# A change to a kernel

A Trainium2 kernel in raw Bass. Each change is traced through the code before it is run; then its result is given, and at the end why.

## The inputs

From the reference program:

~~~python
D_MODEL = 2048
BATCH = 1
SEQ = 512
DEPTH = 1
DEC_BATCH = 8
DEC_SEQ = 8
PAST_LEN = 4096
PAGE_SIZE = 128
D_HEAD = 128
H_SB = 4
H_DSA = 6
KV_DSA = 2
H_NSA = 6
KV_NSA = 2
G_DSA = H_DSA // KV_DSA
G_NSA = H_NSA // KV_NSA
D_MIX = (H_SB + H_DSA + H_NSA) * D_HEAD
IDX_HEADS = 4
IDX_DIM = 64
DSA_TOPK = 256
CMP_BLOCK = 32
SLC_BLOCK = 64
SLC_TOPN = 16
WINDOW = 512
NUM_BUCKETS = 32
MAX_DISTANCE = 1024
Q_BLOCK = 128
EPS = 1e-6
NEG = -1e30
POS_PAD = 1 << 30
D_IN = sum(math.prod(s) for _, s in SPLITS)
QUERY_KEYS = ('sb_q', 'sb_g', 'dsa_q', 'dsa_g', 'idx_q', 'idx_w', 'nsa_q', 'nsa_g', 'nsa_bg')
kernel_name = 'hybrid_stickbreak_dsa_nsa_step'
_drawn_inputs = setup_inputs
def setup_inputs(seed: int = 0) -> dict:
    key = jax.random.key(seed)
    ks = jax.random.split(key, 18)
    n_pages = PAST_LEN // PAGE_SIZE
    n_pool = (DEC_BATCH * n_pages * 5) // 4
    win_keep = min(WINDOW, PAST_LEN)
    nrm = jax.random.normal
    f32 = jnp.float32
    page_table = jax.random.permutation(ks[7], n_pool)[:DEC_BATCH * n_pages].reshape(DEC_BATCH, n_pages).astype(jnp.int32)
    return {
        'x_prompt': nrm(ks[0], (BATCH, SEQ, D_MODEL), f32),
        'x_sample': nrm(ks[1], (DEC_BATCH, DEC_SEQ, D_MODEL), f32),
        'cache_sb_kv': nrm(ks[2], (DEPTH, n_pool, PAGE_SIZE, 2, H_SB, D_HEAD), f32),
        'cache_dsa_kv': nrm(ks[3], (DEPTH, n_pool, PAGE_SIZE, 2, KV_DSA, D_HEAD), f32),
        'cache_dsa_idx': nrm(ks[4], (DEPTH, n_pool, PAGE_SIZE, IDX_DIM), f32),
        'cache_nsa_kv': nrm(ks[5], (DEPTH, n_pool, PAGE_SIZE, 4, KV_NSA, D_HEAD), f32),
        'state_nsa_win': nrm(ks[6], (DEPTH, DEC_BATCH, win_keep, 2, KV_NSA, D_HEAD), f32),
        'page_table': page_table,
        'w_in': nrm(ks[8], (DEPTH, D_MODEL, D_IN), f32) * D_MODEL ** -0.5,
        'w_out': nrm(ks[9], (DEPTH, D_MIX, D_MODEL), f32) * D_MIX ** -0.5,
        'norm_pre': 1.0 + 0.1 * nrm(ks[10], (DEPTH, D_MODEL), f32),
        'norm_post': 1.0 + 0.1 * nrm(ks[11], (DEPTH, D_MODEL), f32),
        'cmp_pe': 0.5 * nrm(ks[12], (DEPTH, CMP_BLOCK, 2, KV_NSA, D_HEAD), f32),
        'cmp_w1': nrm(ks[13], (DEPTH, 2, KV_NSA, CMP_BLOCK * D_HEAD, D_HEAD), f32) * (CMP_BLOCK * D_HEAD) ** -0.5,
        'cmp_w2': nrm(ks[14], (DEPTH, 2, KV_NSA, D_HEAD, D_HEAD), f32) * D_HEAD ** -0.5,
        'rel_bias': 0.5 * nrm(ks[15], (NUM_BUCKETS, H_DSA + H_NSA), f32),
    }
def setup_inputs(seed=0):
    import zlib
    import numpy as np
    out = dict(_drawn_inputs(seed))
    spreads = {}
    factors = {}
    for name, (base, spread) in spreads.items():
        noise = np.random.default_rng([zlib.crc32(name.encode()), seed]).standard_normal(out[name].shape)
        drawn = base * np.exp(spread * noise) if base else spread * noise
        out[name] = __import__('jax').numpy.asarray(drawn.astype(out[name].dtype))
    for name, factor in factors.items():
        out[name] = (out[name] * factor).astype(out[name].dtype)
    return out
~~~

## The kernel

This version passes the check below. Parts that the changes do not touch are left out, as marked.

~~~python
import math
from contextlib import ExitStack
import numpy as np
import concourse.bass as bass
from concourse import mybir
F32 = mybir.dt.float32
BF16 = mybir.dt.bfloat16
F32R = mybir.dt.float32r
I32 = mybir.dt.int32
ALU = mybir.AluOpType
ACT = mybir.ActivationFunctionType
AX = mybir.AxisListType
P = 128
D = 2048
SEQ = 512
NB, NT = 8, 8
NS = NB * NT
PAST = 4096
NPG = PAST // P
KEYS = PAST + NT
DH = 128
# ... lines 22 to 24 left out
CMPB, SLCB = 32, 64
NC = PAST // CMPB
NSB = 65
TOPK_S, TOPK_P = 256, 128
# ... lines 29 to 31 left out
NEG = -1e30
GONE = -3e38
# ... lines 34 to 37 left out
CH = 512
NCH = PAST // CH
PPC = CH // P
# ... lines 41 to 44 left out
DMAX = PAST + NT - 1
LINE = DMAX + P
XW = SEQ + P
# ... lines 48 to 101 left out
class Scope:
# ... lines 103 to 105 left out
    def sb(self, name, shape, dt=F32):
        return self.ctx.enter_context(self.nc.sbuf_tensor(f"{self.tag}_{name}", shape, dt))
    def ps(self, name, shape, dt=F32):
        return self.ctx.enter_context(self.nc.psum_tensor(f"{self.tag}_{name}", shape, dt))
    def sem(self, name):
        self.sems.append(self.nc.alloc_semaphore(f"{self.tag}_{name}"))
# ... lines 112 to 119 left out
def setup_and_norm(nc, io, kept, h_hi, h_lo, h_s, w, w_in):
    with ExitStack() as ctx:
        s = Scope(nc, ctx, "norm")
        XB, TB = 3, 4
# ... lines 124 to 135 left out
        tp = [s.ps(f"tp{i}", [P, 4, P]) for i in range(TB)]
# ... lines 137 to 141 left out
        turned, hT_written, hi_made, lo_made = s.sem("turned"), s.sem("hT_written"), s.sem("hi_made"), s.sem("lo_made")
# ... lines 143 to 147 left out
        rows = [P, P, P, P, NS]
# ... lines 149 to 282 left out
def project_in(nc, io, h_hi, h_lo, h_s, w, w_in):
    with ExitStack() as ctx:
# ... lines 285 to 291 left out
        hi_made, lo_made, w_used, summed, copied = (s.sem(n) for n in ("hi_made", "lo_made", "w_used", "summed", "copied"))
# ... lines 293 to 296 left out
        rows = [P, P, P, P, NS]
# ... lines 298 to 407 left out
    kept.q_sb = keep.sb("q_sb", [P, NB, 4, 32])
    kept.q_dsa = keep.sb("q_dsa", [P, NB, 2, 32])
    kept.q_nsa = keep.sb("q_nsa", [P, NB, 2, 32])
    kept.q_idx = keep.sb("q_idx", [P, 2, NB, 32])
    kept.k_sb = keep.sb("k_sb", [P, 4, NS])
    kept.k_dsa = keep.sb("k_dsa", [P, 2, NS])
    kept.k_slc = keep.sb("k_slc", [P, 2, NS])
    kept.k_win = keep.sb("k_win", [P, 2, NS])
    kept.k_idx = keep.sb("k_idx", [64, NS])
    kept.w_idx = keep.sb("w_idx", [P, 2])
    kept.gates = keep.sb("gates", [P, 4, 3])
def page_numbers(nc, io, table, first, count, engine=mybir.EngineType.SP):
# ... lines 420 to 427 left out
def compress(nc, io, kept):
    with ExitStack() as ctx:
        s = Scope(nc, ctx, "cmp")
        RING = NCH
        HALVES = 2 * NB
        FEW = 32
        F0 = NC - FEW
        PB = SEQ // CMPB
# ... lines 436 to 442 left out
        rows = [s.sb(f"rows{i}", [P, PPC, 2, DH]) for i in range(RING)]
# ... lines 444 to 450 left out
        tp = [s.ps(f"tp{i}", [P, CH]) for i in range(4)]
# ... lines 452 to 461 left out
        turned, x_copied = s.sem("turned"), [s.sem(f"x_copied{p}") for p in range(2)]
# ... lines 463 to 480 left out
        def place(n):
# ... lines 482 to 492 left out
        def _(sp):
# ... lines 494 to 504 left out
            for k in range(HALVES):
# ... lines 506 to 524 left out
                elif k == 7:
                    first = DMAX - SEQ - (P - 1)
# ... lines 527 to 552 left out
        def _(pe):
            def turn(n):
                i, filled = place(n)
                pe.wait_ge(rows_in[i], 64 * filled)
                for a in range(2):
                    if n >= 2:
                        pe.wait_ge(x_copied[a], n - 1)
                    for p in range(PPC):
                        last = pe.transpose(tp[n % 2 * 2 + a][:, p * P:(p + 1) * P], rows[i][:, p, a, :], kept.ident)
                last.then_inc(turned, 1)
# ... lines 563 to 571 left out
            def few_turned(e):
                pe.wait_ge(few_copied, e + 1)
                own = slice(e * 2 * FEW, (e + 1) * 2 * FEW)
                pe.transpose(fewT[:, 2 * e:2 * e + 2, :].rearrange("p a c -> p (a c)"), few[own, :], kept.ident[own, own]).then_inc(hid_summed, 1)
            def outputs(n):
                blocks = PB if n < 2 else NC
# ... lines 578 to 631 left out
        def copy_unit(eng, n):
            own = 0 if eng is nc.vector else 1
            do = eng.copy if own else eng.tensor_copy
# ... lines 635 to 646 left out
        def _(dve):
            def activate(n):
                blocks = PB if n < 2 else NC
# ... lines 650 to 655 left out
            def few_out(e):
                own = slice(e * 2 * FEW, (e + 1) * 2 * FEW)
# ... lines 658 to 689 left out
        def _(act):
            act.preload_act_table_set("natural_log_exp_and_others")
            def exps(n):
                blocks = PB if n < 2 else NC
# ... lines 694 to 753 left out
def index_scores(nc, io, kept):
    with ExitStack() as ctx:
        s = Scope(nc, ctx, "idx")
        BUF, TB = 3, 4
        rows = [s.sb(f"rows{i}", [P, NB, PPC, 64]) for i in range(BUF)]
        kT = [s.sb(f"kT{b}", [P, 2, P]) for b in range(NB)]
        relu = [s.sb(f"relu{g}", [P, CH]) for g in range(2)]
        tp = [s.ps(f"tp{i}", [P, 2, P]) for i in range(TB)]
        sp_ = [s.ps(f"sc{g}", [P, CH]) for g in range(2)]
        total = s.ps("total", [NS, CH])
        rows_in = [[s.sem(f"rows_in{i}_{b}") for b in range(NB)] for i in range(BUF)]
        turned, copied, multiplied = s.sem("turned"), s.sem("copied"), s.sem("multiplied")
# ... lines 766 to 779 left out
        def _(pe):
            def turn(c, b):
                n = c * NB + b
                pe.wait_ge(rows_in[c % BUF][b], 64 * (c // BUF) + 64)
                if n >= TB:
                    pe.wait_ge(copied, n - TB + 1)
                for q in range(2):
                    last = pe.transpose(tp[n % TB][:, q, :], rows[c % BUF][:, b, 2 * q:2 * q + 2, :].rearrange("p a d -> p (a d)"), kept.ident)
                last.then_inc(turned, 1)
# ... lines 789 to 858 left out
def stream(nc, io, kept, tag, *, cache, col, proj_v, heads, per, q, k_new, select=None, dropped_keys=None, bias=None,
# ... lines 860 to 868 left out
    SLOTS = 2 if stick or nch == 1 else 4
    per_bank = CH // acc_w
    banks = groups // per_bank
    with ExitStack() as ctx:
        s = Scope(nc, ctx, tag)
        if stick:
            RING = 6
            k_ring = [s.sb(f"k_rows{i}", [P, PPC, width]) for i in range(RING)]
            v_rows = [s.sb(f"v_rows{i}", [P, per, PPC, width]) for i in range(SLOTS)]
        else:
            rows = [s.sb(f"rows{i}", [P, per, PPC, 2 * width]) for i in range(SLOTS)]
# ... lines 880 to 882 left out
        KTS = 8
        kT = [s.sb(f"kT{i}", [P, CH]) for i in range(KTS)]
        prob = [s.sb(f"prob{i}", [P, CH]) for i in range(2)]
        pT = [s.sb(f"pT{i}", [P, PPC, P]) for i in range(2)]
# ... lines 887 to 890 left out
        if stick:
            soft = [s.sb(f"soft{i}", [P, CH]) for i in range(2)]
            soft_new = s.sb("soft_new", [P, groups, NT])
        else:
# ... lines 895 to 897 left out
            sums = s.sb("sums", [P, groups, nch + 1])
            rcp = s.sb("rcp", [P, groups])
        tp = [s.ps(f"tp{i}", [P, CH]) for i in range(2)]
        sc = [s.ps(f"sc{i}", [P, CH]) for i in range(2)]
# ... lines 902 to 910 left out
        k_turned, kT_copied, scored, sc_read = s.sem("k_turned"), s.sem("kT_copied"), s.sem("scored"), s.sem("sc_read")
# ... lines 912 to 915 left out
        step_dve, step_act, acc_ready, acc_turned, out_done, shrunk = (
# ... lines 917 to 920 left out
        if rounds:
            top_step = s.sem("top_step")
# ... lines 923 to 930 left out
        def before(g, c):
# ... lines 932 to 945 left out
        def _(sp):
# ... lines 947 to 950 left out
            def rows_of(g):
                for c in range(nch):
# ... lines 953 to 957 left out
                    for b in range(per):
# ... lines 959 to 961 left out
                        else:
                            first = (c % 2 * per + b) * PPC
# ... lines 964 to 1007 left out
        def _(pe):
# ... lines 1009 to 1012 left out
            def turn(g, c, j):
                n = c + g * nch
                i, filled = slot(g, c)
                h, b = divmod(j, per)
                if stick:
                    m = n * per + b
                    here = k_ring[m % RING]
                    if h == 0:
                        pe.wait_ge(ring_in[m % RING], (m // RING + 1) * 64)
                else:
                    here = k_rows[i][:, b]
                    if h == 0:
                        pe.wait_ge(k_in[i][b], filled * 64)
                pe.wait_ge(kT_copied, n * items + j + 1)
                for p in range(PPC):
                    last = pe.transpose(tp[j % 2][:, p * P:(p + 1) * P], here[:, p, h * DH:(h + 1) * DH], kept.ident)
                last.then_inc(k_turned, 1)
            def score(g, c, h):
# ... lines 1031 to 1070 left out
            for g in range(groups):
                if select is not None:
                    pe.matmul(sc_new[:, g, :], select[:, g * P:(g + 1) * P], dropped_keys(None), start=True, stop=False, skip_group_check=True)
                for r, (b, own) in enumerate(strips):
                    gb = g * per + b
                    for h in range(heads) if own is None else (own,):
                        last = pe.matmul(sc_new[r * rise:(r + 1) * rise, g, :], q[:, gb, h, :], k_new[:, h, gb * NT:(gb + 1) * NT],
                                         start=(select is None and (not stick or h == 0)), stop=(not stick or h == heads - 1),
                                         skip_group_check=True, tile_position=(0, r * rise))
# ... lines 1080 to 1186 left out
        def _(dve):
# ... lines 1188 to 1267 left out
            def best(steps):
                for i in steps:
                    if i > rounds[0]:
                        dve.wait_ge(top_step, i - rounds[0])
                    if i % 2 == 0:
                        dve.max(kept.top8[:], kept.scores[:]).then_inc(top_step, 1)
                    else:
                        dve.match_replace(kept.scores[:], kept.top8[:], kept.scores[:], GONE).then_inc(top_step, 1)
            def share_of(g, c):
                n, total = g * nch + c, groups * nch
                first, count = rounds[0], len(rounds)
# ... lines 1279 to 1332 left out
            for g in range(groups):
                for h in range(heads):
                    i = g * heads + h if stick else g
                    rows = tp[i // 4][:, i % 4 * P:(i % 4 + 1) * P].rearrange("p (b r) -> p b r", b=per)
                    first = h * (n if stick else rise)
# ... lines 1338 to 1355 left out
def cmp_sample(nc, io, kept):
    with ExitStack() as ctx:
# ... lines 1358 to 1360 left out
        pT = s.sb("pT", [P, 4, P])
        nmax, sums, rcp = s.sb("nmax", [P, 4]), s.sb("sums", [P, 4]), s.sb("rcp", [P, 4])
        imp = s.sb("imp", [P, NSB])
        top8 = s.sb("top8", [P, 8])
        sc = s.ps("sc", [P, 4, NC])
        ip = s.ps("ip", [P, NC])
        tp = s.ps("tp", [P, 4, P])
        ov = s.ps("ov", [P, 4, P])
        scored, step, exped, normed, gate_done, imp_summed, turned, copied, out_summed, out_done = (
            s.sem(n) for n in ("scored", "step", "exped", "normed", "gate_done", "imp_summed", "turned",
                               "copied", "out_summed", "out_done"))
# ... lines 1372 to 1447 left out
def prompt_prepare(nc, io, kept, keep):
    kept.qT = keep.sb("qT", [P, 16, SEQ])
    kept.kT = keep.sb("kT", [P, 10, SEQ])
    kept.v = keep.sb("v", [P, 4, 10 * DH])
    kept.bias = keep.sb("bias", [P, HB, XW])
    kept.dropp = keep.sb("dropp", [P, 4, SEQ], BF16)
    kept.score = keep.sb("score", [P, 4, SEQ])
    kept.pgates = keep.sb("pgates", [P, 4, 18])
    kept.pmask = keep.sb("pmask", [P, C_END - C_PM])
    with ExitStack() as ctx:
        s = Scope(nc, ctx, "pp")
        rows = [s.sb(f"rows{i}", [P, 4, 2 * DH]) for i in range(3)]
# ... lines 1460 to 1466 left out
        tp = [s.ps(f"tp{i}", [P, SEQ]) for i in range(4)]
        gp = [s.ps(f"gp{i}", [P, SEQ]) for i in range(2)]
        sc = [s.ps(f"sc{i}", [P, SEQ]) for i in range(2)]
# ... lines 1470 to 1483 left out
        turned, copied_a, copied_d, gated, biased = s.sem("turned"), s.sem("copied_a"), s.sem("copied_d"), s.sem("gated"), s.sem("biased")
        scored, rectified, weighted, idx_copied = (s.sem("scored"), s.sem("rectified"), s.sem("weighted"), s.sem("idx_copied"))
# ... lines 1486 to 1491 left out
        def schedule(idx, turn, gate, score):
            u = 0
            for i, (kind, n) in enumerate(loads):
                for j in range(2):
# ... lines 1496 to 1500 left out
                    else:
                        gate(i, n + j)
                if kind == "turn" and u < len(idx_units):
                    score(u, *idx_units[u])
                    u += 1
            for n in (16, 17):
                gate(None, n)
            assert u == len(idx_units)
        @block.sync
        def _(sp):
            for i, (kind, n) in enumerate(loads):
                if i >= 3:
                    was, m = loads[i - 3]
                    sp.wait_ge({"idx": idx_turned, "turn": turned, "gate": gate_turned}[was], min(m + 2, 3) if was == "idx" else m + 2)
                width = DH if (kind, n) == ("idx", 2) else 2 * DH
                col = col_of[kind](n)
                sp.dma_start(rows[i % 3][:, :, 0:width], io.proj[0:SEQ, col:col + width].rearrange("(m p) n -> p m n", p=P)).then_inc(rows_in[i % 3], 16)
# ... lines 1518 to 1524 left out
        def _(pool):
            with nc.allow_non_contiguous_dma(reason="a few numbers per row"):
                pool.dma_start(iw[:], io.proj[0:SEQ, IDX_W:IDX_W + 4].rearrange("(m p) n -> p m n", p=P)).then_inc(small_in, 16)
                pool.dma_start(kept.pgates[:], io.proj[0:SEQ, NSA_BG:NSA_BG + 18].rearrange("(m p) n -> p m n", p=P)).then_inc(small_in, 16)
        @block.scalar
        def _(act):
            act.preload_act_table_set("natural_log_exp_and_others")
            act.dma_start(kept.pmask[:], io.consts[:, C_PM:C_END]).then_inc(mask_in, 16)
            src = bass.AP(io.lines.tensor, P - 1, [[HB * XL - 1, P], [XL, HB], [1, XW]])
            act.dma_start(kept.bias[:], src).then_inc(bias_in, 16)
# ... lines 1535 to 1538 left out
            def turn(i, n):
                if n % 2 == 0:
                    return
                act.wait_ge(turned, n + 1)
                if n < n_q:
                    act.activation(kept.qT[:, n, :], tp[n % 4][:], ACT.Copy, scale=SCALE).then_inc(copied_a, 1)
                else:
                    act.copy(kept.kT[:, n - n_q, :], tp[n % 4][:]).then_inc(copied_a, 1)
            def gate(i, n):
# ... lines 1548 to 1553 left out
                act.activation(t, t, ACT.Ln, bias=1.0).then_inc(sig_step, 1)
                act.wait_ge(sig_step, 2 * n + 2)
                act.activation(t, t, ACT.Exp, scale=-1.0).then_inc(sig_made, 1)
            def score(u, i, h):
                w = (i + 1) * P
                act.wait_ge(scored, u + 1)
                if u >= 2:
                    act.wait_ge(weighted, u - 1)
                act.activation(relu[u % 2][:, 0:w], sc[u % 2][:, 0:w], ACT.Relu).then_inc(rectified, 1)
            schedule(idx, turn, gate, score)
            act.wait_ge(small_in, 32)
            act.activation(kept.pgates[:], kept.pgates[:], ACT.Exp, scale=-1.0).then_inc(gated, 1)
        @block.tensor
        def _(pe):
            def tile(i, to, j):
                if j == 0:
                    pe.wait_ge(rows_in[i % 3], 16 * (i // 3 + 1))
                for m in range(4):
                    last = pe.transpose(to[:, m * P:(m + 1) * P], rows[i % 3][:, m, j * DH:(j + 1) * DH], kept.ident)
                return last
            def idx(i, n):
                tile(i, tp[n], n % 2).then_inc(idx_turned, 1)
            def turn(i, n):
                if n < 4:
                    pe.wait_ge(idx_copied, min(2 * n + 2, 5))
                else:
                    pe.wait_ge(copied_a if n % 2 else copied_d, (n - 4) // 2 + 1)
                tile(i, tp[n % 4], n % 2).then_inc(turned, 1)
            def gate(i, n):
# ... lines 1583 to 1586 left out
                else:
                    pe.wait_ge(gate_in, 48)
                    for k in range(8):
                        h = (n - 16) * 8 + k
                        last = pe.transpose(gp[n % 2][:, k * NS:(k + 1) * NS], gate_s[:, h * DH:(h + 1) * DH], kept.ident[0:NS, 0:NS])
                last.then_inc(gate_turned, 1)
            def score(u, i, h):
# ... lines 1594 to 1597 left out
                pe.matmul(sc[u % 2][:, 0:w], iq[:, h, i * P:(i + 1) * P], ik[:, 0:w], start=True, stop=True).then_inc(scored, 1)
            schedule(idx, turn, gate, score)
        @block.vector
        def _(dve):
            pm = kept.pmask[:, 0:XW]
            def idx(i, n):
                dve.wait_ge(idx_turned, n + 1)
                for half in range(2 if n < 2 else 1):
                    to = iq[:, 2 * n + half, :] if n < 2 else ik[:]
                    dve.tensor_copy(to, tp[n][64 * half:64 * half + 64, :]).then_inc(idx_copied, 1)
            def turn(i, n):
                if n % 2:
                    return
                dve.wait_ge(turned, n + 1)
                if n < n_q:
                    dve.tensor_scalar(kept.qT[:, n, :], tp[n % 4][:], SCALE, None, ALU.mult).then_inc(copied_d, 1)
                else:
                    dve.tensor_copy(kept.kT[:, n - n_q, :], tp[n % 4][:]).then_inc(copied_d, 1)
            def gate(i, n):
                dve.wait_ge(sig_made, n + 1)
                if n < 16:
                    dve.tensor_tensor(kept.oT[:, n, :], gp[n % 2][:], sig[n % 2][:], ALU.mult).then_inc(gate_made, 1)
                else:
                    dve.tensor_tensor(sig[n % 2][:], gp[n % 2][:], sig[n % 2][:], ALU.mult).then_inc(gate_made, 1)
                    dve.wait_ge(gate_made, n + 1)
                    to = kept.oTs[:, (n - 16) * 8:(n - 15) * 8, :]
                    dve.tensor_tensor(to, to, sig[n % 2][:].rearrange("p (h t) -> p h t", t=NS), ALU.mult).then_inc(sample_gated, 1)
            def score(u, i, h):
# ... lines 1626 to 1631 left out
                    dve.wait_ge(weighted, u)
                before = score_of[:, i, 0:w] if h else pm[:, SEQ - i * P:SEQ - i * P + w]
                dve.scalar_tensor_tensor(score_of[:, i, 0:w], relu[u % 2][:, 0:w], iw[:, i, h:h + 1], before, ALU.mult, ALU.add).then_inc(weighted, 1)
            schedule(idx, turn, gate, score)
            dve.wait_ge(gated, 1)
            dve.tensor_scalar(kept.pgates[:], kept.pgates[:], 1.0, None, ALU.add).then_inc(gated, 1)
            dve.wait_ge(gated, 2)
            dve.reciprocal(kept.pgates[:], kept.pgates[:]).then_inc(gated, 1)
            dve.wait_ge(bias_in, 16)
            dve.tensor_tensor(kept.bias[:], kept.bias[:], pm.unsqueeze(1).to_broadcast([P, HB, XW]), ALU.add).then_inc(biased, 1)
class Unit:
    def __init__(self, kind, out, tile, q, k, v, bias, gate, first, last):
        self.kind, self.out, self.tile, self.q, self.k, self.v = kind, out, tile, q, k, v
        self.bias, self.gate, self.first, self.last = bias, gate, first, last
        self.off = SEQ - tile * P
        self.w = (tile + 1) * P
        self.blocks = self.w // CMPB
        self.u = None
class Links:
    def __init__(self, sem):
        self.sem, self.n = sem, 0
    def step(self, ins):
        self.n += 1
        ins.then_inc(self.sem, 1)
        return self.n
def prompt_attention(nc, io, kept, keep):
    units = []
    for h in range(4):
        for i in range(4):
            units.append(Unit("stick", h, i, h, h, h, None, None, True, True))
# ... lines 1662 to 1687 stand in the diff
        turned, copied, multiplied, out_done = s.sem("turned"), [s.sem("copied_even"), s.sem("copied_odd")], s.sem("multiplied"), s.sem("out_done")
# ... lines 1689 to 1779 stand in the diff
        def _(act):
            act.preload_act_table_set("natural_log_exp_and_others")
            chain = Links(soft_act)
# ... lines 1783 to 1792 stand in the diff
                act.wait_ge(maxed, x.u - n_stick + 1)
                if x.kind == "win" and x.off:
                    act.wait_ge(padded, padded_before(x) + 1)
                act.activation(all_of(x), all_of(x), ACT.Exp, bias=nmax[:, x.u:x.u + 1], scale=-1.0, accum_out=sums[:, x.u:x.u + 1]).then_inc(exped, 1)
# ... lines 1797 to 1828 stand in the diff
                    dve.wait_ge(soft_dve, 4 * x.u + 3)
                    dve.tensor_tensor(v, z, t, ALU.subtract).then_inc(soft_dve, 1)
                    dve.wait_ge(soft_dve, 4 * x.u + 4)
                    dve.nop().then_inc(added, 1)
# ... lines 1833 to 1843 stand in the diff
                dve.wait_ge(exped, x.u + 1)
                if x.kind == "stick":
                    d = view(x)[:, x.w - P:x.w]
                    dve.tensor_tensor(d, d, tri, ALU.mult).then_inc(ready_stick, 1)
                    return
                r = rcp[:, x.u:x.u + 1]
                if x.kind == "cmp" and x.tile == 0:
# ... lines 1851 to 1888 stand in the diff
        PIECES, KP = 8, 2
        RAW, SPLIT = 3, 4
        NCK = D // CH
        o_hi, o_lo = s.sb("o_hi", [P, 16, SEQ], F32R), s.sb("o_lo", [P, 16, SEQ], F32R)
        o_s = s.sb("o_s", [P, 16, 2, NS], F32R)
        w = [s.sb(f"w{i}", [P, KP, CH]) for i in range(RAW)]
        w_hi = [s.sb(f"w_hi{i}", [P, KP, CH], F32R) for i in range(SPLIT)]
        w_lo = [s.sb(f"w_lo{i}", [P, KP, CH], F32R) for i in range(SPLIT)]
        y_p = kept.oT[:].rearrange("p h t -> p (h t)").rearrange("p (m n) -> p m n", n=D)
        y_s, low = s.sb("y_s", [NS, D]), s.sb("low", [NS, CH])
        gain = s.sb("gain", [P, D])
        x = [s.sb(f"x{i}", [P, D]) for i in range(2)]
        sq = s.sb("sq", [P, CH])
        ss, rstd = s.sb("ss", [P, 5, NCK]), s.sb("rstd", [P, 5])
        acc = [s.ps(f"acc{i}", [P, CH]) for i in range(8)]
        w_in, x_in, stored = [[s.sem(f"{n}{i}") for i in range(k)] for n, k in (("w_in", RAW), ("x_in", 2), ("stored", 2))]
        gain_in = s.sem("gain_in")
        hi_made, lo_made, w_used, o_hi_made, o_lo_made = (s.sem(n) for n in ("hi_made", "lo_made", "w_used", "o_hi_made", "o_lo_made"))
        summed, squared, low_copied, low_added, evicted = (s.sem(n) for n in ("summed", "squared", "low_copied", "low_added", "evicted"))
        var, rooted, done = s.sem("var"), s.sem("rooted"), s.sem("done")
        block = ctx.enter_context(nc.Block())
        rows = [P, P, P, P, NS]
        pieces = [(c, e) for c in range(NCK) for e in range(PIECES)]
        last_c = 5 * (NCK - 1)
        def y_at(m):
            return y_p[:, m, :] if m < 4 else y_s[:]
        def wait_used(eng, n):
            c, e = pieces[n]
            if e < PIECES - 1:
                eng.wait_ge(w_used, c * (PIECES - 1) + e + 1)
            else:
                eng.wait_ge(summed, 5 * c + 5)
        @block.sync
        def _(sp):
            def load_x(m):
                if m >= 2:
                    sp.wait_ge(done, m - 1)
                sp.dma_start(x[m % 2][0:rows[m], :], io.xp[m * P:(m + 1) * P, :] if m < 4 else io.xs).then_inc(x_in[m % 2], 16)
            src = io.w_out.rearrange("(h p) n -> p h n", p=P)
            for n, (c, e) in enumerate(pieces):
# ... lines 1929 to 1949 left out
        def root(act, m):
            r = rstd[0:rows[m], m:m + 1]
# ... lines 1952 to 1956 left out
        def _(act):
            act.preload_act_table_set("natural_log_exp_and_others")
            for h in range(16):
                act.copy(o_hi[:, h, :], kept.oT[:, h, :]).then_inc(o_hi_made, 1)
                if h == 1:
                    act.copy(o_s[:, :, 0, :], kept.oTs[:]).then_inc(o_hi_made, 1)
            for c in range(NCK):
                for m in range(5):
# ... lines 1965 to 1970 left out
                    else:
                        if c:
                            act.wait_ge(low_added, c)
                        act.copy(low[:], acc[i % 8][NS:P, :]).then_inc(low_copied, 1)
                        act.wait_ge(low_added, c + 1)
                        src = y_s[:, c * CH:(c + 1) * CH]
                    act.activation(sq[0:rows[m], :], src, ACT.Square, accum_out=ss[0:rows[m], m, c:c + 1]).then_inc(squared, 1)
# ... lines 1978 to 1981 left out
        def _(pe):
            for n, (c, e) in enumerate(pieces):
# ... lines 1984 to 1987 left out
                for m in range(5):
# ... lines 1989 to 1992 left out
                    for k in range(KP):
                        h = e * KP + k
                        first, final = h == 0, h == 15
                        if m < 4:
                            r = slice(m * P, (m + 1) * P)
                            pe.matmul(to[:], o_hi[:, h, r], hi[:, k, :], start=first, stop=False)
                            pe.matmul(to[:], o_lo[:, h, r], hi[:, k, :], start=False, stop=False)
                            last = pe.matmul(to[:], o_hi[:, h, r], lo[:, k, :], start=False, stop=final)
                        else:
                            both = lambda **kw: pe.matmul(to[:], o_s[:, h, :, :].rearrange("p a t -> p (a t)"), hi[:, k, :], **kw)
                            if first:
# ... lines 2004 to 2012 left out
        def _(dve):
# ... lines 2014 to 2018 left out
            def evict(i):
                c, m = divmod(i, 5)
                here = slice(c * CH, (c + 1) * CH)
                if m < 4:
                    dve.wait_ge(squared, i + 1)
                    dve.tensor_tensor(y_p[:, m, here], acc[i % 8][:], gain[:, here], ALU.mult).then_inc(evicted, 1)
                else:
# ... lines 2026 to 2028 left out
                    dve.tensor_tensor(y_s[:, here], y_s[:, here], gain[0:NS, here], ALU.mult).then_inc(evicted, 1)
            def root_of(m):
                r = rows[m]
                dve.wait_ge(squared, last_c + m + 1)
                dve.tensor_reduce(rstd[0:r, m:m + 1], ss[0:r, m, :], AX.X, ALU.add).then_inc(var, 1)
                dve.wait_ge(var, 2 * m + 1)
                dve.tensor_scalar(rstd[0:r, m:m + 1], rstd[0:r, m:m + 1], 1.0 / D, EPS, ALU.mult, ALU.add).then_inc(var, 1)
            def result(m):
# ... lines 2037 to 2040 left out
                dve.scalar_tensor_tensor(y, y, rstd[0:rows[m], m:m + 1], x[m % 2][0:rows[m], :], ALU.mult, ALU.add).then_inc(done, 1)
            split(0)
            for e in range(PIECES):
                for h in (2 * e, 2 * e + 1):
                    dve.wait_ge(o_hi_made, h + 1 + (h > 1))
                    dve.tensor_tensor(o_lo[:, h, :], kept.oT[:, h, :], o_hi[:, h, :], ALU.subtract).then_inc(o_lo_made, 1)
# ... lines 2047 to 2071 left out
        kept = Kept()
        kept.consts = s.sb("consts", [P, C_KEPT])
        kept.ident = kept.consts[:, C_ID:C_ID + P]
        kept.sel_e = s.sb("sel_e", [P, 4 * P], BF16)
        kept.sel_d = s.sb("sel_d", [NS, 4 * P], BF16)
        kept.ident_b = s.sb("ident_b", [P, P], BF16)
        kept.pages = s.sb("pages", [1, NB * NPG], I32)
        kept.paired = s.sb("paired", [1, NB * NPG], I32)
        kept.by_chunk = s.sb("by_chunk", [1, NB * NPG], I32)
        kept.ends = s.sb("ends", [P, NC])
# ... lines 2082 to 2088 left out
        kept.cmp_kp = s.sb("cmp_kp", [P, 2, 16])
        kept.cmp_vp = s.sb("cmp_vp", [16, 2, DH])
        kept.oTs = s.sb("oTs", [P, 16, NS])
# ... lines 2092 to 2100 left out
            kept.top8 = sample.sb("top8", [NS, 8])
# ... lines 2102 to 2111 left out
        kept.oT = s.sb("oT", [P, 16, SEQ])
# ... lines 2113 to 2119 left out
_OUTS = [(1, SEQ, D), (NB, NT, D), (1, 1, SEQ, 2, 4, DH), (1, NB, NT, 2, 4, DH), (1, 1, SEQ, 2, 2, DH), (1, NB, NT, 2, 2, DH),
         (1, 1, SEQ, 64), (1, NB, NT, 64), (1, 1, SEQ, 4, 2, DH), (1, NB, NT, 4, 2, DH),
         (1, 1, WIN, 2, 2, DH), (1, NB, WIN, 2, 2, DH)]
def describe(nc, shapes):
    def inp(name, shape, dt=F32):
        return nc.dram_tensor(f"in_{name}_dram", shape, dt, kind="ExternalInput").ap()
# ... lines 2126 to 2149 left out
    outs = [nc.dram_tensor(f"out_{i}_dram", shape, F32, kind="ExternalOutput").ap() for i, shape in enumerate(_OUTS)]
# ... lines 2151 to 2173 left out
~~~

## The check

Each version is built for the chip and then run in the instruction-level simulator with its race detector on. The run must end, and the outputs must be finite and agree with the reference within bounds. A version can fail by a data race, a semaphore race, a deadlock, NaN or inf, wrong values, a read of memory that it has not written, or a refusal by the build. The simulator fills memory that was never written with NaN and refuses most reads of bytes that still belong to an earlier tile.

## Change 1, to the kernel above

~~~diff
--- before.py
+++ after.py
@@ -1662,26 +1662,30 @@
     n_stick = len(units)
     for h in range(6):
         for i in range(4):
-            units.append(Unit("dsa", 4 + h, i, 4 + h, 4 + h // 3, 4 + h // 3, h, None, True, True))
-    for h in range(6):
-        for i in range(4):
             units.append(Unit("slc", 10 + h, i, 10 + h, 6 + h // 3, 6 + h // 3, 6 + h, 6 + h, True, False))
             units.append(Unit("win", 10 + h, i, 10 + h, 8 + h // 3, 8 + h // 3, 6 + h, 12 + h, False, False))
             units.append(Unit("cmp", 10 + h, i, 10 + h, h // 3, h // 3, 6 + h, h, False, True))
+    n_free = len(units)
+    for h in range(6):
+        for i in range(4):
+            units.append(Unit("dsa", 4 + h, i, 4 + h, 4 + h // 3, 4 + h // 3, h, None, True, True))
     N = len(units)
     for u, x in enumerate(units):
         x.u = u
     outs = [x.u for x in units if x.last and x.tile == 3]
+    place = {units[u].out: n for n, u in enumerate(outs)}
+    LB, SB, TB = 6, 3, 3
+    TURN, MUL = 3, 5
     with ExitStack() as ctx:
         s = Scope(nc, ctx, "pa")
-        L = [s.sb(f"logits{i}", [P, XW]) for i in range(4)]
-        soft = s.sb("soft", [P, SEQ])
+        L = [s.sb(f"logits{i}", [P, XW]) for i in range(LB)]
+        softs = [s.sb(f"soft{i}", [P, SEQ]) for i in range(2)]
         top8 = s.sb("top8", [P, 3, 8])
-        pT = [s.sb(f"pT{i}", [P, 4, P]) for i in range(2)]
+        pT = [s.sb(f"pT{i}", [P, 4, P]) for i in range(TB)]
         nmax, sums, rcp = s.sb("nmax", [P, N]), s.sb("sums", [P, N]), s.sb("rcp", [P, N])
         pad_max = s.sb("pad_max", [P, 6, 4])
-        sc = [s.ps(f"sc{i}", [P, SEQ]) for i in range(2)]
-        tp = [s.ps(f"tp{i}", [P, 4, P]) for i in range(2)]
+        sc = [s.ps(f"sc{i}", [P, SEQ]) for i in range(SB)]
+        tp = [s.ps(f"tp{i}", [P, 4, P]) for i in range(TB)]
         ov = [s.ps(f"ov{i}", [P, 4, P]) for i in range(2)]
         cleared, scored, added, padded, maxed, exped, rcp_ready, ready_stick, ready = (
             s.sem(n) for n in ("cleared", "scored", "added", "padded", "maxed", "exped", "rcp_ready", "ready_stick", "ready"))
@@ -1689,91 +1693,93 @@
         soft_act, soft_dve, small = s.sem("soft_act"), s.sem("soft_dve"), s.sem("small")
         top_step, dropped = s.sem("top_step"), s.sem("dropped")
         block = ctx.enter_context(nc.Block())
-        assert n_stick >= TOPK_P // 8
+        n_ops = TOPK_P // 8 * 6
+        ops_until = lambda u: min(n_ops, (u + 1) * n_ops // (n_free - 4))
         def padded_before(x):
             return sum(y.kind == "win" and y.off > 0 and y.u < x.u for y in units)
         def view(x):
             if x.kind == "cmp":
-                return L[x.u % 4][:, 0:x.blocks]
-            return L[x.u % 4][:, x.off:x.off + x.w]
+                return L[x.u % LB][:, 0:x.blocks]
+            return L[x.u % LB][:, x.off:x.off + x.w]
         def all_of(x):
-            return L[x.u % 4][:, 0:XW] if x.kind == "win" else view(x)
+            return L[x.u % LB][:, 0:XW] if x.kind == "win" else view(x)
         @block.tensor
         def _(pe):
             def score(x):
-                if x.u >= 2:
-                    before = units[x.u - 2]
+                if x.u >= SB:
+                    before = units[x.u - SB]
                     if before.kind == "stick":
-                        pe.wait_ge(added, x.u - 1)
+                        pe.wait_ge(added, before.u + 1)
                     else:
                         pe.wait_ge(maxed, before.u - n_stick + 1)
                 q = kept.qT[:, x.q, x.tile * P:(x.tile + 1) * P]
                 if x.kind == "cmp":
-                    pe.matmul(sc[x.u % 2][:, 0:x.blocks], q, kept.cmp_kp[:, x.k, 0:x.blocks], start=True, stop=True).then_inc(scored, 1)
+                    pe.matmul(sc[x.u % SB][:, 0:x.blocks], q, kept.cmp_kp[:, x.k, 0:x.blocks], start=True, stop=True).then_inc(scored, 1)
                     return
                 dropping = x.kind == "dsa" and x.tile > 0
                 if dropping:
                     pe.wait_ge(dropped, 3)
-                    pe.matmul(sc[x.u % 2][:, 0:x.w], kept.ident_b[:], kept.dropp[:, x.tile, 0:x.w], start=True, stop=False)
-                pe.matmul(sc[x.u % 2][:, 0:x.w], q, kept.kT[:, x.k, 0:x.w], start=not dropping, stop=True).then_inc(scored, 1)
+                    pe.matmul(sc[x.u % SB][:, 0:x.w], kept.ident_b[:], kept.dropp[:, x.tile, 0:x.w], start=True, stop=False)
+                pe.matmul(sc[x.u % SB][:, 0:x.w], q, kept.kT[:, x.k, 0:x.w], start=not dropping, stop=True).then_inc(scored, 1)
             def turn(x):
                 if x.kind == "stick":
                     pe.wait_ge(ready_stick, x.u + 1)
                 else:
                     pe.wait_ge(ready, x.u - n_stick + 1)
-                if x.u >= 2:
-                    pe.wait_ge(copied[x.u % 2], x.u // 2)
+                if x.u >= TB:
+                    pe.wait_ge(copied[(x.u - TB) % 2], (x.u - TB) // 2 + 1)
                 if x.kind == "cmp":
-                    last = pe.transpose(tp[x.u % 2][:, 0, :], L[x.u % 4][:, 0:P], kept.ident)
+                    last = pe.transpose(tp[x.u % TB][:, 0, :], L[x.u % LB][:, 0:P], kept.ident)
                 else:
                     for j in range(x.tile + 1):
-                        last = pe.transpose(tp[x.u % 2][:, j, :], view(x)[:, j * P:(j + 1) * P], kept.ident)
+                        last = pe.transpose(tp[x.u % TB][:, j, :], view(x)[:, j * P:(j + 1) * P], kept.ident)
                 last.then_inc(turned, 1)
             def product(x):
                 pe.wait_ge(copied[x.u % 2], x.u // 2 + 1)
-                if x.tile == 0 and x.first and x.out >= 2:
-                    pe.wait_ge(out_done, x.out - 1)
-                to = ov[x.out % 2][:, x.tile, :]
+                if x.tile == 0 and x.first and place[x.out] >= 2:
+                    pe.wait_ge(out_done, place[x.out] - 1)
+                to = ov[place[x.out] % 2][:, x.tile, :]
                 if x.kind == "cmp":
-                    last = pe.matmul(to, kept.cmp_vp[0:x.blocks, x.v, :], pT[x.u % 2][0:x.blocks, 0, :], start=False, stop=True, skip_group_check=True)
+                    last = pe.matmul(to, kept.cmp_vp[0:x.blocks, x.v, :], pT[x.u % TB][0:x.blocks, 0, :], start=False, stop=True, skip_group_check=True)
                 else:
                     for j in range(x.tile + 1):
-                        last = pe.matmul(to, kept.v[:, j, x.v * DH:(x.v + 1) * DH], pT[x.u % 2][:, j, :],
+                        last = pe.matmul(to, kept.v[:, j, x.v * DH:(x.v + 1) * DH], pT[x.u % TB][:, j, :],
                                          start=(x.first and j == 0), stop=(x.last and j == x.tile), skip_group_check=True)
                 last.then_inc(multiplied, 1)
-            pe.wait_ge(cleared, 4)
-            for u in range(N + 3):
+            pe.wait_ge(cleared, LB)
+            for u in range(N + MUL):
                 if u < N:
                     score(units[u])
-                if 2 <= u < N + 2:
-                    turn(units[u - 2])
-                if u >= 3:
-                    product(units[u - 3])
+                if TURN <= u < N + TURN:
+                    turn(units[u - TURN])
+                if u >= MUL:
+                    product(units[u - MUL])
         def copy(eng, x):
             eng.wait_ge(turned, x.u + 1)
-            if x.u >= 2:
-                eng.wait_ge(multiplied, x.u - 1)
+            if x.u >= TB:
+                eng.wait_ge(multiplied, x.u - TB + 1)
             do = eng.copy if x.u % 2 else eng.tensor_copy
             n = 1 if x.kind == "cmp" else x.tile + 1
             rows = x.blocks if x.kind == "cmp" else P
-            do(pT[x.u % 2][0:rows, 0:n, :], tp[x.u % 2][0:rows, 0:n, :]).then_inc(copied[x.u % 2], 1)
+            do(pT[x.u % TB][0:rows, 0:n, :], tp[x.u % TB][0:rows, 0:n, :]).then_inc(copied[x.u % 2], 1)
         @block.gpsimd
         def _(pool):
-            for i in range(4):
+            for i in range(LB):
                 pool.memset(L[i][:, 0:P], 0.0).then_inc(cleared, 1)
-            pool.wait_ge(cleared, 4)
+            pool.wait_ge(cleared, LB)
             def normalise(x):
                 if x.kind == "stick":
                     return
                 pool.wait_ge(rcp_ready, x.u - n_stick + 1)
                 v = view(x)
-                pool.tensor_scalar(v, v, rcp[:, x.u:x.u + 1], 1.0, ALU.mult, ALU.mult).then_inc(ready, 1)
+                gate = 1.0 if x.gate is None else kept.pgates[:, x.tile, x.gate:x.gate + 1]
+                pool.tensor_scalar(v, v, rcp[:, x.u:x.u + 1], gate, ALU.mult, ALU.mult).then_inc(ready, 1)
             for u in range(N + 1):
                 if u < N and units[u].kind == "win":
-                    pool.wait_ge(turned, u - 3)
+                    pool.wait_ge(turned, u - LB + 1)
                     x = units[u]
                     if x.off:
-                        pool.tensor_scalar(L[u % 4][:, 0:x.off], kept.bias[:, x.bias, 0:x.off], -1.0, 1.0, ALU.mult, ALU.mult).then_inc(padded, 1)
+                        pool.tensor_scalar(L[u % LB][:, 0:x.off], kept.bias[:, x.bias, 0:x.off], -1.0, 1.0, ALU.mult, ALU.mult).then_inc(padded, 1)
                 if u:
                     normalise(units[u - 1])
         @block.scalar
@@ -1783,10 +1789,10 @@
             def exp(x):
                 if x.kind == "stick":
                     act.wait_ge(scored, x.u + 1)
-                    if x.u:
-                        act.wait_ge(soft_dve, 4 * x.u)
-                    t = soft[:, 0:x.w]
-                    act.wait_ge(soft_act, chain.step(act.activation(t, sc[x.u % 2][:, 0:x.w], ACT.Abs)))
+                    if x.u >= 2:
+                        act.wait_ge(soft_dve, 4 * x.u - 4)
+                    t = softs[x.u % 2][:, 0:x.w]
+                    act.wait_ge(soft_act, chain.step(act.activation(t, sc[x.u % SB][:, 0:x.w], ACT.Abs)))
                     act.wait_ge(soft_act, chain.step(act.activation(t, t, ACT.Exp, scale=-1.0)))
                     chain.step(act.activation(t, t, ACT.Ln, bias=1.0))
                     return
@@ -1797,32 +1803,32 @@
             def exp_stick(x):
                 act.wait_ge(soft_dve, 4 * x.u + 4)
                 act.activation(view(x), view(x), ACT.Exp).then_inc(exped, 1)
-            for u in range(N + 3):
+            for u in range(N + TURN):
+                if u < N:
+                    exp(units[u])
                 if 1 <= u <= n_stick:
                     exp_stick(units[u - 1])
-                if u < N:
-                    exp(units[u])
-                if 2 <= u < N + 2 and u % 2:
-                    copy(act, units[u - 2])
+                if u >= TURN and (u - TURN) % 2:
+                    copy(act, units[u - TURN])
         @block.vector
         def _(dve):
             chain = Links(small)
             tri = kept.pmask[:, C_TRI - C_PM:C_TRI - C_PM + P]
-            dve.wait_ge(cleared, 4)
-            for h in range(6):
-                for i in range(4):
-                    chain.step(dve.tensor_reduce(pad_max[:, h, i:i + 1], kept.bias[:, 6 + h, 0:SEQ - i * P], AX.X, ALU.max, negate=True))
+            dve.wait_ge(cleared, LB)
+            pad_step = {}
+            def pad(h, i):
+                pad_step[h, i] = chain.step(dve.tensor_reduce(pad_max[:, h, i:i + 1], kept.bias[:, 6 + h, 0:SEQ - i * P], AX.X, ALU.max, negate=True))
             def add(x):
-                if x.u >= 4:
-                    dve.wait_ge(turned, x.u - 3)
+                if x.u >= LB:
+                    dve.wait_ge(turned, x.u - LB + 1)
                 v = view(x)
                 if x.kind == "stick":
-                    t = soft[:, 0:x.w]
-                    z = sc[x.u % 2][:, 0:x.w]
+                    t = softs[x.u % 2][:, 0:x.w]
+                    z = sc[x.u % SB][:, 0:x.w]
                     dve.wait_ge(soft_act, 3 * x.u + 3)
                     dve.scalar_tensor_tensor(t, z, 0.0, t, ALU.max, ALU.add).then_inc(soft_dve, 1)
                     dve.wait_ge(soft_dve, 4 * x.u + 1)
-                    d = soft[:, x.w - P:x.w]
+                    d = softs[x.u % 2][:, x.w - P:x.w]
                     dve.tensor_tensor(d, d, tri, ALU.mult).then_inc(soft_dve, 1)
                     dve.wait_ge(soft_dve, 4 * x.u + 2)
                     dve.tensor_tensor_scan(t[:, ::-1], t[:, ::-1], t[:, ::-1], 0.0, ALU.add, ALU.bypass).then_inc(soft_dve, 1)
@@ -1833,11 +1839,11 @@
                     return
                 dve.wait_ge(scored, x.u + 1)
                 b = kept.bias[:, x.bias, x.off:x.off + x.w]
-                z, floor = sc[x.u % 2][:, 0:x.w], 3e38
+                z, floor = sc[x.u % SB][:, 0:x.w], 3e38
                 if x.kind == "cmp":
-                    b, z = kept.bias[:, x.bias, x.off + CMPB - 1:x.off + x.w:CMPB], sc[x.u % 2][:, 0:x.blocks]
+                    b, z = kept.bias[:, x.bias, x.off + CMPB - 1:x.off + x.w:CMPB], sc[x.u % SB][:, 0:x.blocks]
                 elif x.kind == "win" and x.off:
-                    dve.wait_ge(small, 24)
+                    dve.wait_ge(small, pad_step[x.bias - 6, x.tile])
                     floor = pad_max[:, x.bias - 6, x.tile:x.tile + 1]
                 dve.tensor_tensor_reduce(v, z, b, -1.0, floor, ALU.add, ALU.min, nmax[:, x.u:x.u + 1]).then_inc(maxed, 1)
             def invert(x):
@@ -1851,38 +1857,45 @@
                     v = view(x)
                     cm = kept.pmask[:, C_CM - C_PM:C_CM - C_PM + x.blocks]
                     dve.wait_ge(small, chain.step(dve.scalar_tensor_tensor(v, v, 1.0, cm, ALU.mult, ALU.mult, accum_out=sums[:, x.u:x.u + 1])))
-                dve.wait_ge(small, chain.step(dve.tensor_scalar(r, sums[:, x.u:x.u + 1], 1e-30, None, ALU.max)))
-                if x.gate is None:
-                    dve.reciprocal(r, r).then_inc(rcp_ready, 1)
+                total = sums[:, x.u:x.u + 1]
+                if x.kind == "cmp" and x.tile == 0:
+                    dve.wait_ge(small, chain.step(dve.tensor_scalar(r, total, 1e-30, None, ALU.max)))
+                    total = r
+                dve.reciprocal(r, total).then_inc(rcp_ready, 1)
+            def best(n):
+                r, i = divmod(n, 6)
+                if i < 3:
+                    own = kept.score[:, i + 1, 0:(i + 2) * P]
+                    if r:
+                        dve.wait_ge(top_step, n - 2)
+                    dve.max(top8[:, i, :], own).then_inc(top_step, 1)
                 else:
-                    dve.wait_ge(small, chain.step(dve.reciprocal(r, r)))
-                    dve.tensor_tensor(r, r, kept.pgates[:, x.tile, x.gate:x.gate + 1], ALU.mult).then_inc(rcp_ready, 1)
-            def best(r):
-                if r:
-                    dve.wait_ge(top_step, r * 6)
-                for i in range(1, 4):
-                    dve.max(top8[:, i - 1, :], kept.score[:, i, 0:(i + 1) * P]).then_inc(top_step, 1)
-                for i in range(1, 4):
-                    dve.wait_ge(top_step, r * 6 + i)
-                    dve.match_replace(kept.score[:, i, 0:(i + 1) * P], top8[:, i - 1, :], kept.score[:, i, 0:(i + 1) * P], GONE).then_inc(top_step, 1)
-            for u in range(N + 4):
+                    own = kept.score[:, i - 2, 0:(i - 1) * P]
+                    dve.wait_ge(top_step, n - 2)
+                    dve.match_replace(own, top8[:, i - 3, :], own, GONE).then_inc(top_step, 1)
+            for u in range(N + MUL + 1):
                 if u < N:
                     add(units[u])
-                if u < TOPK_P // 8:
-                    best(u)
-                if u == TOPK_P // 8 - 1:
-                    dve.wait_ge(top_step, TOPK_P // 8 * 6)
-                    for i in range(1, 4):
-                        dve.tensor_scalar(kept.dropp[:, i, 0:(i + 1) * P], kept.score[:, i, 0:(i + 1) * P], GONE / 2, NEG, ALU.is_gt, ALU.mult).then_inc(dropped, 1)
                 if 1 <= u <= N:
                     invert(units[u - 1])
-                if 2 <= u < N + 2 and u % 2 == 0:
-                    copy(dve, units[u - 2])
-                if u - 4 in outs:
-                    dve.wait_ge(multiplied, u - 3)
-                    h = units[u - 4].out
-                    to = kept.oT[:, h, :].rearrange("p (m t) -> p m t", m=4)
-                    dve.tensor_tensor(to, to, ov[h % 2][:], ALU.mult).then_inc(out_done, 1)
+                if TURN <= u < N + TURN and (u - TURN) % 2 == 0:
+                    copy(dve, units[u - TURN])
+                if u - MUL - 1 in outs:
+                    dve.wait_ge(multiplied, u - MUL)
+                    x = units[u - MUL - 1]
+                    to = kept.oT[:, x.out, :].rearrange("p (m t) -> p m t", m=4)
+                    dve.tensor_tensor(to, to, ov[place[x.out] % 2][:], ALU.mult).then_inc(out_done, 1)
+                if u < n_free:
+                    for n in range(ops_until(u - 1), ops_until(u)):
+                        best(n)
+                    if u < 4:
+                        pad(0, u)
+                    elif u >= n_stick and (u - n_stick) % 12 < 4 and (u - n_stick) // 12 < 5:
+                        pad((u - n_stick) // 12 + 1, (u - n_stick) % 12)
+                if n_free - 4 <= u < n_free - 1:
+                    i = u - (n_free - 4) + 1
+                    dve.wait_ge(top_step, n_ops)
+                    dve.tensor_scalar(kept.dropp[:, i, 0:(i + 1) * P], kept.score[:, i, 0:(i + 1) * P], GONE / 2, NEG, ALU.is_gt, ALU.mult).then_inc(dropped, 1)
 def finish(nc, io, kept, keep):
     with ExitStack() as ctx:
         s = Scope(nc, ctx, "fin")
~~~

### Trace

1. Hunks in order.
- Unit order: 16 stick units, then slc/win/cmp (72), then dsa (24). n_stick = 16, n_free = 88, N = 112. `place` numbers the outputs.
- Buffers: `L` 4→6 (`LB`), `soft`→two `softs`, `pT` 2→3, PSUM `sc` 2→3, `tp` 2→3, `ov` 2.
- PE: lags become `TURN` = 3 and `MUL` = 5. Waits on `added`, `maxed`, `copied`, `out_done`, `cleared` are recomputed.
- `copy`: three slots, wait on `multiplied`.
- Pool: six memsets, `turned` wait `u - LB + 1`, gate folded into `normalise`.
- ACT: `soft_dve` wait loosened, and `exp` now stands before `exp_stick` in the loop.
- DVE: pad maxima spread out, top-k spread out, `invert` shortened, outputs and `dropp` moved.

2. Space. PSUM is 3 + 3 + 2 tiles of 2 KiB, so 8 banks, all that there are. In SBUF the growth is 5120 + 2048 + 2048 = 9216 bytes a partition, giving a scope of about 27 KiB. `prompt_prepare` stands over the same long-lived tensors with `rows` alone at 12288 bytes. The printed long-lived tensors add to about 164 KB, plus consts whose sizes are not printed. Against roughly 208 KiB usable the margin looks wide, though the total cannot be closed exactly.

3. `sc` reuse. `score(3)` has before = unit 0 and waits `added` ≥ 1. `score(19)` has before = unit 16 and waits `maxed` ≥ 1. `score(18)` has before = unit 15, a stick unit, so `added` ≥ 16. Each wait names the last reader of slot u % 3, as ACT's Abs precedes DVE's chain through `soft_act`.

4. `tp` and `pT` reuse. `turn(3)` waits `copied[0]` ≥ 1, which is unit 0. `turn(4)` waits `copied[1]` ≥ 1, unit 1. `turn(111)` waits `copied[0]` ≥ 55, unit 108. `copy(3)` waits `multiplied` ≥ 1, the product of unit 0. These counts agree with slot u % 3.

5. `L` reuse. `add(6)` waits `turned` ≥ 1, unit 0. Pool's pad for u = 17 waits `turned` ≥ 12, unit 11, which shares slot 5. DVE and Pool then write disjoint columns of a win slot. Closed by those `turned` waits.

6. `softs`. `exp(2)` waits `soft_dve` ≥ 4, and unit 0 finishes its four steps at exactly 4. `exp(15)` waits 56 = unit 13's end. Slot u % 2 is free each time.

7. Output banks. outs are 3, 7, 11, 15, 27, ..., 87, 91, ..., 111. Head 10 has place 4, head 4 has place 10. A unit with place p waits `out_done` ≥ p − 1, the drain of p − 2 in the same bank. Within a bank tiles go 0 to 3 and each tile's slc/win/cmp group closes before the next start, so clearing bits harms no open group.

8. Can the loops lock? DVE iteration k needs `scored` k + 1. PE gets there after turn(k − 4) and product(k − 6), which need DVE iterations up to k − 3. ACT `exp(k)` needs only DVE's add(k), add(k − 2) or PE's score. `exp_stick(k − 1)` needs `soft_dve` 4k from add(k − 1). No cycle appears.

9. Top-k. n_ops = 96 and ops_until(83) = 84·96//84 = 96. `best(6)` waits `top_step` ≥ 4, the count after op 3, which replaced in the same row; `best(3)` waits ≥ 1, the max of op 0. `dropp` is made at u = 84 to 86 after `top_step` ≥ 96, and PE waits `dropped` ≥ 3 at unit 89. Pads: head 0 at u = 0..3, head 1 at 16..19 (first used at unit 29), head 5 at 64..67; `pad_step` exists before each use.

10. Pool's `normalise` takes two [P, 1] fp32 pointer scalars in SBUF, or an immediate 1.0; no PSUM operand. `pgates` was finished in an earlier scope. In `invert`, only cmp tile 0 can have a zero sum, and it keeps the 1e-30 floor.

11. The ACT swap: does the count in `exped` still name the unit? `invert(x)` does `dve.wait_ge(exped, x.u + 1)`. Both `exp` (non-stick) and `exp_stick` do `.then_inc(exped, 1)`. For stick trips u = 1 to 15, `exp(u)` increments only `soft_act`, so after trip 15 `exped` stands at 15, for units 0 to 14.

Trip u = 16: `exp(units[16])` comes first. Unit 16 is slc head 0 tile 0; it waits `maxed` ≥ 1 (DVE's add(16)) and increments `exped` to 16. Only then does `exp_stick(units[15])` run, since `1 <= u <= n_stick` holds at 16; it writes `view(15)` in `L[3]` and brings `exped` to 17.

DVE iteration 16 does add(16), then `invert(units[15])`, which waits `exped` ≥ 16. That is met by unit 16's exponential in `L[4]`, not by unit 15's in `L[3]`. DVE then runs `dve.tensor_tensor(d, d, tri, ALU.mult)` on columns w − P to w of `view(15)`, 128 columns that ACT's Exp over 512 columns is reading and writing.

12. Does another wait order the pair? add(16) waits `turned` ≥ 11 and `scored` ≥ 17, and neither depends on `exp_stick(15)`. ACT's `soft_dve` ≥ 64 orders DVE's subtraction before the Exp, not the Exp before the multiplication. The Trainium skill says engines run independently and synchronise only through semaphores, so nothing holds DVE back. In the old loop `exp_stick` stood first, which kept count 16 for unit 15.

13. After that trip the count is right again: `invert(16)` waits 17, reached once `exp_stick(15)` is done. `turn(15)` follows `ready_stick` ≥ 16, set by the early multiplication, so PE may also transpose `L[3]` while ACT still writes it. Both increments come from ACT in one fixed order, so the wait is not met by rival increments; the fault is in the memory accesses.

14. Weighing. Slots, banks, top-k and output order close. The swap leaves unit 15's ACT Exp and DVE triangle multiplication on `L[3]` unordered on every schedule, and a race detector should report it at trip 16, before wrong values reach the comparison. The forecast is a data race.

Verdict before the run: it fails with a data race (chance of passing: 4 in 100).

### Result

The version failed with a data race.

~~~text
RaceCondition: Single-core race (core 0)
READ(pa_logits3) without proper synchronization with prior op WRITE(pa_logits3) which is Activation instruction #1469, but this READ is only synchronized with Activation instructions through #1468.
Prior Instruction I-31410 : ACT Activation wait:S[pa_soft_dve]>=64 out=[dt.float32@pa_logits3_set+128:[[640, 128], [1, 512]]] in=[dt.float32@pa_logits3_set+128:[[640, 128], [1, 512]], 0, 1, 0] func=ActivationFunctionType.Exp  update:S[pa_exped]++1
Current Instruction I-32042 : DVE TensorTensor wait:S[pa_exped]>=16 out=[dt.float32@pa_logits3_set+512:[[640, 128], [1, 128]]] in=[dt.float32@pa_logits3_set+512:[[640, 128], [1, 128]], dt.float32@kept_pmask_set+704:[[832, 128], [1, 128]]] op=AluOpType.mult  update:S[pa_ready_stick]++1
~~~

## Trying a fix

Steps 11 to 13 found this: Exp #1469 (I-31410, `soft_dve` >= 64) on `pa_logits3` races DVE multiplication I-32042 (`exped` >= 16), synchronised only through #1468. The repair restores unit order in `exped` at trip 16; other trips keep the new order.

~~~diff
--- before.py
+++ after.py
@@ -1805,7 +1805,9 @@
                 act.activation(view(x), view(x), ACT.Exp).then_inc(exped, 1)
             for u in range(N + TURN):
+                if u == n_stick:
+                    exp_stick(units[u - 1])
                 if u < N:
                     exp(units[u])
-                if 1 <= u <= n_stick:
+                if 1 <= u < n_stick:
                     exp_stick(units[u - 1])
                 if u >= TURN and (u - TURN) % 2:
~~~

At trip 16 `exp_stick(units[15])` now raises `exped` to 16 and unit 16 raises it to 17, so every `invert` names its own unit. The moved Exp needs only `soft_dve` 64 from add(15), which depends on nothing later in ACT, so no cycle arises. No space or other count changes. The remaining risk is a second fault hidden behind the early stop, in the dsa units or output banks, whose printed waits close when recounted. Chance of passing: 89 in 100.

The patched version passed the check.

The pass confirms that the reported race is gone, in the simulator; the patched version was not run on a chip. The patch cures the fault: count 16 is again unit 15's exponential. It puts unit 15's exponential back ahead of unit 16's at trip 16, and keeps the new order elsewhere. A separate semaphore for `exp_stick`, read by the stick branch of `invert`, would be another place to mend; the other units would then have to wait for `exped` >= `x.u - n_stick + 1`, since the stick units would no longer count in it.

## Why change 1 failed

The rule is that a count reached by two kinds of work, where the waiter reads it as a unit index (here `x.u + 1`), names a unit only while the issuing engine increments it in unit order. It follows from the code's own wait in `invert` and from the Trainium skill: engines run independently, and only semaphores order them. The original loop put `exp_stick` first, so the handover kept unit order. A chip could therefore multiply or transpose half-written logits; not run.

The trace in hindsight. The forecast was right. Step 11 decided it: its recount of `exped` at the handover gave the pair that the message reported. Step 12 rightly found that `soft_dve`, `turned` and `scored` do not order that pair. One step says too much: step 8 has ACT's `exp(k)` need only DVE or PE, but a win unit also waits on Pool's `padded`; that wait rests on earlier units alone, so the finding of no cycle stands. Step 2 leaves its SBUF total open, since the sizes of consts are not printed; the failing version already settled that doubt, because it was built and reached the simulator. The patched version keeps the new slots, banks, lags and top-k schedule, and its pass supports the findings of steps 3 to 10 without testing any hunk alone. The early PE transpose named in step 13 follows from the same `ready_stick` increment and goes away with the patch.

To carry over. When two kinds of work increment one counting semaphore and a waiter reads the count as a unit index, recount the increments in the issuing engine's new order after any reordering, above all at the trip where one kind hands over to the other.
